# First-tile weight setup moved ahead of the layer-0 convolution, with smaller staging, DRAM-side band casts, piecewise final stores and reloads, and a reordered attention plan

A Trainium2 kernel in raw Bass for eight cores, reviewed for correctness before it was run.

## The reference

~~~python
import math
import jax, jax.numpy as jnp
from jax import lax
import numpy as np
D_MODEL = 1024
BATCH = 8
SEQ = 4096
DEPTH = 2
D_MIX = D_MODEL
D_A = D_MIX // 2
D_B = D_MIX - D_A
GROUP_DIM = 64
K_A = 3
K_B = 31
N_MEM = 256
N_XHEADS = 4
XHEAD_DIM = D_MODEL // N_XHEADS
D_FF = 4 * D_MODEL
D_IN = 3 * D_A + 2 * D_B
EPS = 1e-6
kernel_name = "hybrid_shortconv_conformer_memxattn"
def rms_norm(x, g):
    x32 = x.astype(jnp.float32)
    y = x32 * lax.rsqrt(jnp.mean(x32 * x32, axis=-1, keepdims=True) + EPS)
    return (y * g.astype(jnp.float32)).astype(x.dtype)
def layer_norm(x, g, b):
    x32 = x.astype(jnp.float32)
    mu = jnp.mean(x32, axis=-1, keepdims=True)
    var = jnp.mean(jnp.square(x32 - mu), axis=-1, keepdims=True)
    y = (x32 - mu) * lax.rsqrt(var + EPS)
    return (y * g.astype(jnp.float32) + b.astype(jnp.float32)).astype(x.dtype)
def causal_dwconv(x, w):
    k, c = w.shape
    return lax.conv_general_dilated(
        x, w.reshape(k, 1, c).astype(x.dtype),
        window_strides=(1,), padding=[(k - 1, 0)],
        dimension_numbers=("NWC", "WIO", "NWC"),
        feature_group_count=c)
def mixer_block(u, w_in, conv_a_w, conv_b_w, conv_b_bias, ln_b_g, ln_b_b, w_out):
    z = jnp.einsum("bsd,de->bse", u, w_in)
    b_a, c_a, h_a, v_b, g_b = jnp.split(
        z, [D_A, 2 * D_A, 3 * D_A, 3 * D_A + D_B], axis=-1)
    y_a = b_a * causal_dwconv(c_a * h_a, conv_a_w)
    glu = v_b * jax.nn.sigmoid(g_b)
    cb = causal_dwconv(glu, conv_b_w) + conv_b_bias.astype(glu.dtype)
    y_b = jax.nn.silu(layer_norm(cb, ln_b_g, ln_b_b))
    y = jnp.concatenate([y_a, y_b], axis=-1)
    return jnp.einsum("bse,ed->bsd", y, w_out)
def memory_cross_attention(q_in, m, w_q, w_kv, w_xo):
    b, s, _ = q_in.shape
    q = jnp.einsum("bsd,de->bse", q_in, w_q).reshape(b, s, N_XHEADS, XHEAD_DIM)
    kv = jnp.einsum("bmd,de->bme", m, w_kv)
    k, v = jnp.split(kv, 2, axis=-1)
    k = k.reshape(b, N_MEM, N_XHEADS, XHEAD_DIM)
    v = v.reshape(b, N_MEM, N_XHEADS, XHEAD_DIM)
    scores = jnp.einsum("bshd,bmhd->bhsm", q, k).astype(jnp.float32) * (1.0 / math.sqrt(XHEAD_DIM))
    p = jax.nn.softmax(scores, axis=-1).astype(v.dtype)
    o = jnp.einsum("bhsm,bmhd->bshd", p, v).reshape(b, s, D_MODEL)
    return jnp.einsum("bse,ed->bsd", o, w_xo)
def sqrelu_mlp(u, w_up, w_down):
    h = jnp.square(jax.nn.relu(jnp.einsum("bsd,df->bsf", u, w_up)))
    return jnp.einsum("bsf,fd->bsd", h, w_down)
def setup_inputs(seed: int = 0) -> dict:
    key = jax.random.key(seed)
    ks = jax.random.split(key, 20)
    f32 = jnp.float32
    def nrm(k, shape, scale):
        return jax.random.normal(k, shape, f32) * scale
    def gain(k, shape):
        return 1.0 + 0.02 * jax.random.normal(k, shape, f32)
    res_scale = (2.0 * DEPTH) ** -0.5
    return {
        "x": nrm(ks[0], (BATCH, SEQ, D_MODEL), 1.0),
        "mem": nrm(ks[1], (BATCH, N_MEM, D_MODEL), 1.0),
        "norm_mix_g": gain(ks[2], (DEPTH, D_MODEL)),
        "w_in": nrm(ks[3], (DEPTH, D_MODEL, D_IN), D_MODEL ** -0.5),
        "conv_a_w": nrm(ks[4], (DEPTH, K_A, D_A), K_A ** -0.5),
        "conv_b_w": nrm(ks[5], (DEPTH, K_B, D_B), K_B ** -0.5),
        "conv_b_bias": nrm(ks[6], (DEPTH, D_B), 0.02),
        "ln_b_g": gain(ks[7], (DEPTH, D_B)),
        "ln_b_b": nrm(ks[8], (DEPTH, D_B), 0.02),
        "w_out": nrm(ks[9], (DEPTH, D_MIX, D_MODEL), D_MIX ** -0.5 * res_scale),
        "norm_x_g": gain(ks[10], (DEPTH, D_MODEL)),
        "norm_mem_g": gain(ks[11], (DEPTH, D_MODEL)),
        "w_q": nrm(ks[12], (DEPTH, D_MODEL, D_MODEL), D_MODEL ** -0.5),
        "w_kv": nrm(ks[13], (DEPTH, D_MODEL, 2 * D_MODEL), D_MODEL ** -0.5),
        "w_xo": nrm(ks[14], (DEPTH, D_MODEL, D_MODEL), D_MODEL ** -0.5 * res_scale),
        "norm_ffn_g": gain(ks[15], (DEPTH, D_MODEL)),
        "w_up": nrm(ks[16], (DEPTH, D_MODEL, D_FF), D_MODEL ** -0.5),
        "w_down": nrm(ks[17], (DEPTH, D_FF, D_MODEL), D_FF ** -0.5 * res_scale),
        "final_g": gain(ks[18], (D_MODEL,)),
    }
def reference(x, mem, norm_mix_g, w_in, conv_a_w, conv_b_w, conv_b_bias, ln_b_g, ln_b_b, w_out,
              norm_x_g, norm_mem_g, w_q, w_kv, w_xo, norm_ffn_g, w_up, w_down, final_g):
    h = x
    for l in range(DEPTH):
        u = rms_norm(h, norm_mix_g[l])
        h = h + mixer_block(u, w_in[l], conv_a_w[l], conv_b_w[l], conv_b_bias[l],
                            ln_b_g[l], ln_b_b[l], w_out[l])
        q_in = rms_norm(h, norm_x_g[l])
        m = rms_norm(mem, norm_mem_g[l])
        h = h + memory_cross_attention(q_in, m, w_q[l], w_kv[l], w_xo[l])
        h = h + sqrelu_mlp(rms_norm(h, norm_ffn_g[l]), w_up[l], w_down[l])
    return rms_norm(h, final_g)
~~~

## The kernel before

This version passed the check below.

Parts that the change does not touch are left out, as marked.

~~~python
from contextlib import ExitStack
from collections import deque
import numpy as np
import concourse.bass as bass
import concourse.mybir as mybir
from concourse.bass_utils import run_bass_kernel_spmd
F32 = mybir.dt.float32
BF16 = mybir.dt.bfloat16
ALU = mybir.AluOpType
AF = mybir.ActivationFunctionType
AX = mybir.AxisListType
D = 1024
SEQ = 4096
NB = 8
NMEM = 256
DEPTH = 2
T = 512
NS = 2
TT = NS * T
EPS = 1e-6
KB = 31
KA = 3
PH = 4
TAU = T // PH
CW = NS * TAU
NM = 9
HM = NM - 1
NG = 16
RING = 10
SLOT = 2 * NM * 128
GRAN = {"sb": 64, "ps": 2048, "wbf": 1}
C_G, C_V, C_C, C_H, C_B = 0, 2, 4, 6, 8
C_OUT = 10
C_UP = 14
C_DN = 30
C_K = 46
C_VP = 50
C_QT = 54
C_XO = 58
NW_L = 62
W_CONV = 0
W_AQ = 8
W_VW = 12
NWB_L = 16
V_MIX, V_X, V_FFN, V_MEM, V_CA, V_CBB, V_LNG, V_LNB = 0, 8, 16, 24, 32, 44, 60, 76
NV_L = 92
V_FINAL = DEPTH * NV_L
V_EPS = V_FINAL + 8
V_EPSQ = V_FINAL + 9
NV = V_FINAL + 10
class Ref:
    __slots__ = ("ap", "space", "lo", "hi", "quads", "ivs")
    def __init__(self, ap, space, lo, hi, quads=(0, 1, 2, 3), ivs=None):
        self.ap, self.space, self.lo, self.hi, self.quads, self.ivs = ap, space, lo, hi, quads, ivs
    def grans(self):
# ... lines 56 to 60 left out
class Buf:
    def __init__(self, arena, off, nelem, dt, stride=T):
        self.off, self.n, self.dt, self.stride = off, nelem, dt, stride
        self.esz = 4 if dt == F32 else 2
        assert off % 4 == 0 and (nelem * self.esz) % 4 == 0
        w = arena[:, off // 4:(off + nelem * self.esz) // 4]
        self.full = w if dt == F32 else w.bitcast(BF16)
    def ref(self, ap, lo, hi, quads=(0, 1, 2, 3)):
        return Ref(ap, "sb", self.off + lo * self.esz, self.off + hi * self.esz, quads)
    def refs(self, ap, ivs, quads=(0, 1, 2, 3)):
        iv = [(self.off + a * self.esz, self.off + b * self.esz) for a, b in ivs]
        return Ref(ap, "sb", iv[0][0], iv[-1][1], quads, iv)
    def r(self, lo=0, hi=None):
        hi = self.n if hi is None else hi
        return self.ref(self.full[:, lo:hi], lo, hi)
    def c(self, j, a=0, b=None):
        b = self.stride if b is None else b
        return self.r(j * self.stride + a, j * self.stride + b)
    def r3(self, j0, j1, a=0, b=None):
        b = self.stride if b is None else b
        ap = self.full[:, j0 * self.stride:j1 * self.stride].rearrange("p (c t) -> p c t", t=self.stride)[:, :, a:b]
        return self.refs(ap, [(j * self.stride + a, j * self.stride + b) for j in range(j0, j1)])
class Sched:
    ENGS = ("pe", "act", "dve", "pool", "sp")
    def __init__(self, esem):
# ... lines 86 to 89 left out
        self.g = {}
    def _needs(self, eng, reads, writes, is_dma):
        needs = {}
        def need(tok):
# ... lines 94 to 119 left out
    def _push(self, eng, needs, emit, sem, amt):
# ... lines 121 to 126 left out
        self.streams[eng].append((waits, emit, sem, amt))
    def _note(self, tok, reads, writes):
        for w in writes:
            for g in w.grans():
                self.g[g] = [tok, {}]
        for r in reads:
            for g in r.grans():
# ... lines 134 to 137 left out
                st[1][tok[0].name] = tok
    def op(self, eng, emit, reads=(), writes=(), dma_sem=None):
        is_dma = dma_sem is not None
        needs, need = self._needs(eng, reads, writes, is_dma)
# ... lines 142 to 175 left out
def build_nc(ntiles=SEQ // TT, nlayers=DEPTH):
    nc = bass.Bass("TRN2", target_bir_lowering=False)
    xT = nc.dram_tensor("xT", [D, SEQ], F32, kind="ExternalInput").ap()
    memT = nc.dram_tensor("memT", [D, NMEM], F32, kind="ExternalInput").ap()
    wts = nc.dram_tensor("wts", [DEPTH * NW_L, 128, 2048], F32, kind="ExternalInput").ap()
    vecs = nc.dram_tensor("vecs", [128, NV], F32, kind="ExternalInput").ap()
    bands = nc.dram_tensor("bands", [(DEPTH - 1) * 8, 128, SLOT], F32, kind="ExternalInput").ap()
    taps = nc.dram_tensor("taps", [128, NG * NM * PH], F32, kind="ExternalInput").ap()
    cst = nc.dram_tensor("cst", [128, 128 + 128 + 32], F32, kind="ExternalInput").ap()
    outT = nc.dram_tensor("outT", [D, SEQ], F32, kind="ExternalOutput").ap()
    wbf = nc.dram_tensor("wbf", [DEPTH * NWB_L, 128, SLOT], BF16, kind="Internal").ap()
    xT3 = xT.rearrange("(c p) t -> p c t", p=128)
    outT3 = outT.rearrange("(c p) t -> p c t", p=128)
    memT3 = memT.rearrange("(c p) t -> p c t", p=128)
    es = ExitStack()
    with es:
        ARENA_BYTES = 212800
        arena_t = es.enter_context(nc.sbuf_tensor("arena", [128, ARENA_BYTES // 4], F32))
        arena = arena_t[:, :]
        psums = [es.enter_context(nc.psum_tensor(f"ps{i}", [128, 512], F32)) for i in range(8)]
        sem = {}
        names = ["pe", "act", "dve", "pool", "spq", "misc", "xs0", "xs1", "xh0", "xh1", "o0", "o1", "st0", "st1", "mm0", "mm1"]
        names += [f"xa{i}" for i in range(8)]
        names += [f"w{i}" for i in range(RING)] + [f"wc{i}" for i in range(RING)]
        names += [f"si{i}{j}" for i in range(4) for j in range(2)]
        names += [f"so{i}{j}{k}" for i in range(4) for j in range(2) for k in range(NS)]
        names += [f"oc{i}{j}" for i in range(NS) for j in range(4)]
        for n in names:
            sem[n] = es.enter_context(nc.semaphore(n))
        S = Sched({"pe": sem["pe"], "act": sem["act"], "dve": sem["dve"], "pool": sem["pool"], "sp": sem["spq"]})
        off = [0]
        def alloc(nelem, dt, stride=T):
            esz = 4 if dt == F32 else 2
# ... lines 209 to 230 left out
        RA = [alloc(T, F32) for _ in range(NS)]
        RB = [alloc(T, F32) for _ in range(NS)]
        RC = [alloc(T, F32) for _ in range(NS)]
# ... lines 234 to 249 left out
        ln_v = alloc(CW, F32, CW)
        assert off[0] <= glc.off
        yb = Buf(arena, glc.off, NG * CW, BF16, CW)
        off[0] = U0
        PT = alloc(8 * TT, BF16, TT)
        pn = [alloc(4 * 512, BF16, 512) for _ in range(3)]
        smalls = [alloc(8, F32, 1) for _ in range(8)]
        stgA1 = alloc(4 * 2048, BF16, 2048)
        stgW1 = alloc(4 * 2048, BF16, 2048)
        assert off[0] <= U1
        off[0] = U0
        hid = alloc(32 * TT, BF16, TT)
        assert off[0] <= U1
        off[0] = U1
        stgA = [Buf(arena, U0, 4 * 2048, BF16, 2048), stgA1]
        stgW = [Buf(arena, U0 + 16384, 4 * 2048, BF16, 2048), stgW1]
        assert U0 + 32768 <= chb[0].off
        cstf = Buf(arena, ycat.off, 288, F32, 32)
        tapb = Buf(arena, ycat.off + 2048, NG * NM * PH, F32, NM * PH)
        memf = [Buf(arena, b.off, 4 * NMEM, F32, NMEM) for b in (acc[0], RC[0])]
        rmem = Buf(arena, accb[0].off, NMEM, F32)
        memn = [Buf(arena, X0 + 4096 * l, 8 * NMEM, BF16, NMEM) for l in range(DEPTH)]
        kvt = [Buf(arena, SQ0 + 2048 * i, 4 * NMEM, BF16, NMEM) for i in range(2)]
        off[0] = U1
        vref = vec.r()
        eps_ref = vec.r(V_EPS, V_EPS + 1)
        epsq_ref = vec.r(V_EPSQ, V_EPSQ + 1)
        cnt = {"ps": 0, "aux": 0, "tmp": 0, "sq": 0, "chb": 0, "touch": 0, "st": 0, "alt": 0}
        def rot(name, items):
            i = cnt[name] % len(items)
            cnt[name] += 1
# ... lines 281 to 302 left out
        def tick():
            tick_no[0] += 1
            tasks[:] = [t for t in tasks if t in young or step(t)]
            young.clear()
            while pending and pending[0][0] <= tick_no[0]:
                pending.pop(0)[1].run()
            if bg:
                bg.popleft()()
            if builds and tick_no[0] > 6 and tick_no[0] % 2:
                builds.popleft()()
        def spawn(task):
            if step(task):
                tasks.append(task)
                young.add(task)
        def finish_tasks():
            while tasks:
                tasks[:] = [t for t in tasks if step(t)]
        def later(n, fn):
            lz = Later(fn)
            pending.append((tick_no[0] + n, lz))
            pending.sort(key=lambda x: x[0])
            return lz
        def drain_bg():
            while bg:
                bg.popleft()()
        seq = []
        wb_ready = set()
        def w_id(l, c):
            return ("f", l * NW_L + c)
        def b_id(l, c):
            return ("b", l * NWB_L + c)
        def conv_id(ti, l, i):
            if ti:
                return b_id(l, W_CONV + i)
            return ("c", (l - 1) * 8 + i) if l else ("d", i)
        builds = deque()
        built = set()
        def band_build(i, slot):
            st3 = slot.full.rearrange("p (k q) -> p k q", q=32)
            nk = 2 * NM * PH
            e3 = cstf.full[:, 256:288].unsqueeze(1).to_broadcast([128, nk, 32])
            w3_ = tapb.full[:, i * nk:(i + 1) * nk].unsqueeze(2).to_broadcast([128, nk, 32])
            S.op("dve", lambda e: e.tensor_tensor(out=st3, in0=e3, in1=w3_, op=ALU.mult),
                 reads=[cstf.r(), tapb.r()], writes=[slot.r()])
            built.add(i)
        def setup_order(l):
            o = []
            pend_q = []
            for hd in range(4):
                o += [w_id(l, C_K + hd), w_id(l, C_VP + hd)]
                if hd > 0:
                    o += [w_id(l, C_QT + hd - 1), w_id(l, C_XO + hd - 1)]
            return o + [w_id(l, C_QT + 3), w_id(l, C_XO + 3)]
        for ti in range(ntiles):
            for l in range(nlayers):
                for jp in range(2):
                    seq += [w_id(l, C_G + jp), w_id(l, C_V + jp), w_id(l, C_C + jp), w_id(l, C_H + jp)]
                seq += [conv_id(ti, l, i) for i in range(8)]
                seq += [w_id(l, C_B), w_id(l, C_B + 1)]
                if ti == 0 and l == 0:
                    seq += setup_order(0)
                seq += [w_id(l, C_OUT + i) for i in range(4)]
                seq += [b_id(l, W_AQ + i) for i in range(4)]
                seq += [b_id(l, W_VW + i) for i in range(4)]
                if ti == 0 and l == 0 and nlayers > 1:
                    seq += setup_order(1)
                seq += [w_id(l, C_UP + i) for i in range(16)]
                seq += [w_id(l, C_DN + i) for i in range(16)]
        ring = {"pos": 0, "loaded": 0, "freed": 0}
        def ring_pump():
            while ring["loaded"] < min(len(seq), ring["freed"] + RING):
                i = ring["loaded"]
                kind, cid = seq[i]
                slot = slots[i % RING]
                if kind == "d":
                    builds.append(lambda cid=cid, slot=slot: band_build(cid, slot))
                elif kind != "b":
                    n, src = (SLOT, bands[cid]) if kind == "c" else (2048, wts[cid])
                    S.op("pool", lambda e, o=slot.full[:, 0:n], s=src: e.dma_start(out=o, in_=s),
                         reads=[h[1].r()] if 2 <= i < RING else [], writes=[slot.r(0, n)], dma_sem=sem[f"wc{i % RING}"])
                else:
                    if cid not in wb_ready:
                        return
                    n = SLOT if cid % NWB_L < W_AQ else 2048
                    S.op("sp", lambda e, o=slot.full[:, 0:n], s=wbf[cid][:, 0:n]: e.dma_start(out=o, in_=s),
                         reads=[Ref(None, "wbf", cid, cid + 1)], writes=[slot.r(0, n)], dma_sem=sem[f"w{i % RING}"])
                ring["loaded"] += 1
        def ring_get(key):
            p = ring["pos"]
            assert seq[p] == key, (p, seq[p], key)
            ring_pump()
            assert ring["loaded"] > p
            while key[0] == "d" and key[1] not in built:
                builds.popleft()()
            ring["pos"] = p + 1
            return slots[p % RING]
        def ring_free(n):
            ring["freed"] += n
            assert ring["freed"] <= ring["pos"]
            ring_pump()
        def wb_store(cid, src):
            n = src.ap.shape[1]
            S.op("sp", lambda e, o=wbf[cid][:, 0:n], s=src.ap: e.dma_start(out=o, in_=s),
                 reads=[src], writes=[Ref(None, "wbf", cid, cid + 1)], dma_sem=sem[f"st{rot('st', range(2))}"])
            wb_ready.add(cid)
        def mm(ps, pairs, reads, first=True, last=True):
            def emit(e, ps=ps, pairs=pairs):
                n = len(pairs)
                ins = None
                for i, (l_, r_) in enumerate(pairs):
                    ins = e.matmul(ps.ap, lhsT=l_, rhs=r_, start=(first and i == 0), stop=(last and i == n - 1))
                return ins
            S.op("pe", emit, reads=reads, writes=[ps])
        def act(out, in_, func, scale=1.0, bias=None, extra_reads=(), accum=None):
            def emit(e):
# ... lines 418 to 432 left out
        def stt(eng, out, a, s, b, op0, op1, extra_reads=()):
            S.op(eng, lambda e: e.scalar_tensor_tensor(out=out.ap, in0=a.ap, scalar=s, in1=b.ap, op0=op0, op1=op1),
                 reads=[a, b] + list(extra_reads), writes=[out])
        def copy(eng, out, a):
            S.op(eng, lambda e: e.tensor_copy(out=out.ap, in_=a.ap), reads=[a], writes=[out])
        def memset(eng, out, val):
# ... lines 439 to 452 left out
        def part(b, k, s):
            return b.c(k, s * T, (s + 1) * T)
        def wk(slot, n):
            return slot.full[:, 0:2048].rearrange("p (k c) -> p k c", c=n)
        def mm_split(ps, pairs, slot_refs, rs, cuts):
            for a, b in zip((0,) + cuts, cuts + (8,)):
                mm(ps, pairs[a:b], slot_refs + rs[a:b], first=(a == 0), last=(b == 8))
        def grp(slot, jj, src, s, view=part, cuts=()):
            tick()
            ps = next_ps()
# ... lines 463 to 466 left out
        class Rms:
            def __init__(self, acc_, accb_):
                self.n, self.done, self.acc, self.accb = 0, 0, acc_, accb_
            def add(self, src, *more, lag=1):
                self.n += 1
                n = self.n
# ... lines 473 to 562 left out
        def mem_norm():
# ... lines 564 to 570 left out
            act(rmem.r(), rmem.r(), AF.Exp, scale=-0.5)
        def mem_apply(l, c0):
            for c in range(c0, c0 + 4):
                stt("dve", memn[l].c(c), memf[c // 4].c(c % 4), vcol(l * NV_L + V_MEM + c), rmem.r(), ALU.mult, ALU.mult,
                    extra_reads=[vref])
        for cs in ((0, 1, 2), (3, 4, 5), (6, 7)):
            bg.append(lambda cs=cs: [first_use(1, c) for c in cs])
        bg.append(lambda: (copy("dve", identb.r(), cstf.r(0, 128)), copy("dve", bones.r(), cstf.r(128, 256))))
        for i in range(4):
            bg.append(lambda i=i: mem_sq(i))
        bg.append(lambda: None)
        bg.append(mem_norm)
        for l in range(nlayers):
            for c0 in (0, 4):
                bg.append(lambda l=l, c0=c0: mem_apply(l, c0))
        def setup(l):
            finish_tasks()
            stA, stW = stgA[l], stgW[l]
            def kv(hd):
                for w, which in ((C_K, 0), (C_VP, 1)):
                    slot = ring_get(w_id(l, w + hd))
                    w3 = wk(slot, 256)
                    ps = next_ps()
                    for eb in range(2):
                        mm(sub(ps, eb * 256, eb * 256 + 256),
                           [(w3[:, k, eb * 128:(eb + 1) * 128], memn[l].full[:, k * NMEM:(k + 1) * NMEM]) for k in range(8)],
                           [slot.r(0, 2048), memn[l].r()])
                    copy("dve", kvt[hd % 2].r(which * 512, which * 512 + 512), ps)
                    ring_free(1)
            def prod(hd):
                b = kvt[hd % 2]
                slot = ring_get(w_id(l, C_QT + hd))
                w3 = wk(slot, 1024)
                for dp in range(4):
                    ps = next_ps()
                    for dd in range(2):
                        db = dp * 2 + dd
                        mm(sub(ps, dd * 256, dd * 256 + 256),
                           [(w3[:, eb, db * 128:(db + 1) * 128], b.full[:, eb * 256:(eb + 1) * 256]) for eb in range(2)],
                           [slot.r(0, 2048), b.r(0, 512)])
                    kh, d4 = (dp * 2) // 4, (dp * 2) % 4
                    base, hc = ((hd // 2) * 2 + kh) * 2048 + d4 * 512, (hd % 2) * 256
                    o = stA.ref(stA.full[:, base:base + 1024].rearrange("p (k c) -> p k c", c=512)[:, :, hc:hc + 256], base, base + 1024)
                    i_ = Ref(ps.ap.rearrange("p (k c) -> p k c", c=256), "ps", ps.lo, ps.hi)
                    if dp % 2:
                        copy("dve", o, i_)
                    else:
                        act(o, i_, AF.Copy)
                ring_free(1)
                slot = ring_get(w_id(l, C_XO + hd))
                w3 = wk(slot, 1024)
                for mc in range(2):
                    for dh in range(2):
                        ps = next_ps()
                        mm(ps, [(b.full[:, 512 + eb * 256 + mc * 128:512 + eb * 256 + (mc + 1) * 128],
                                 w3[:, eb, dh * 512:(dh + 1) * 512]) for eb in range(2)],
                           [slot.r(0, 2048), b.r(512, 1024)])
                        k = hd * 2 + mc
                        base = dh * 4096 + k * 256
                        o = stW.ref(stW.full[:, dh * 4096:(dh + 1) * 4096].rearrange("p (i r) -> p i r", r=2048)[:, :, k * 256:(k + 1) * 256],
                                    base, base + 2048 + 256)
                        i_ = Ref(ps.ap.rearrange("p (i c) -> p i c", c=256), "ps", ps.lo, ps.hi)
                        if dh:
                            copy("dve", o, i_)
                        else:
                            act(o, i_, AF.Copy)
                ring_free(1)
                if hd % 2:
                    for i in range(2):
                        wb_store(l * NWB_L + W_AQ + hd - 1 + i, stA.c(hd - 1 + i))
            for hd in range(4):
                kv(hd)
                if hd > 0:
                    prod(hd - 1)
            prod(3)
            for i in range(4):
                wb_store(l * NWB_L + W_VW + i, stW.c(i))
        def mixer(l, ti, lz, bgwork):
            vb = l * NV_L
            wa = vb + V_CA
            def gv_part(jp):
                sg = ring_get(w_id(l, C_G + jp))
                sv = ring_get(w_id(l, C_V + jp))
                for s in range(NS):
                    gates = []
                    for jj in range(2):
                        psg = grp(sg, jj, xg, s)
                        lz[s].run()
                        t = tmp()
                        tt("dve", t.r(), psg, RA[s].r(), ALU.mult)
# ... lines 661 to 699 left out
            for a in range(4):
                for half, eng in enumerate(("sp", "pool")):
                    items = []
                    for q in (2 * half, 2 * half + 1):
                        i_ = glu.full[a * 32:(a + 1) * 32, :].rearrange("p (j q t) -> p j q t", j=4, q=PH)[:, :, q, :]
                        o = glc.full[q * 32:(q + 1) * 32, 4 * a * glc.stride:(4 * a + 4) * glc.stride]
                        o = o.rearrange("p (g t) -> p g t", t=glc.stride)[:, :, HM:HM + CW]
                        items.append((lambda e, o=o, i_=i_: e.dma_start(out=o, in_=i_),
                                      [glu.ref(None, 0, 4 * TT, (a,))],
                                      [glc.ref(None, 4 * a * glc.stride, (4 * a + 4) * glc.stride, (q,))]))
                    S.dma_group(eng, items, sem[f"si{a}{half}"])
            ch_part(1)
            def conv_evac(cc, ps):
                for gg in range(2):
                    g = 2 * cc + gg
                    act(cb.c(g), sub(ps, gg * CW, (gg + 1) * CW), AF.Identity, bias=vcol(vb + V_CBB + g), extra_reads=[vref])
                pair = cb.r(2 * cc * CW, (2 * cc + 2) * CW)
                sq = ln_q if cc == 0 else tmp()
                act(sq.r(), pair, AF.Square)
                yield
                if cc == 1:
                    tt("dve", ln_s.r(), cb.r(0, 2 * CW), pair, ALU.add)
                elif cc > 1:
                    tt("dve", (ln_sb if cc == 7 else ln_s).r(), ln_s.r(), pair, ALU.add)
                if cc > 0:
                    tt("dve", (ln_qb if cc == 7 else ln_q).r(), ln_q.r(), sq.r(), ALU.add)
            for cc in range(8):
                tick()
                slot = ring_get(conv_id(ti, l, cc))
                if ti == 0:
                    wb_store(l * NWB_L + W_CONV + cc, slot.r())
                ps = next_ps()
                for gg in range(2):
                    g = 2 * cc + gg
                    g0 = g * glc.stride
                    mm(sub(ps, gg * CW, (gg + 1) * CW),
                       [(slot.full[:, (gg * NM + m) * 128:(gg * NM + m + 1) * 128], glc.full[:, g0 + HM - m:g0 + HM - m + CW]) for m in range(NM)],
                       [slot.r(), glc.c(g)])
                ring_free(1)
                spawn(conv_evac(cc, ps))
            copy("dve", gluh[l].r3(0, NG), glc.r3(0, NG, CW, CW + HM))
            def bc(b, s):
                return Ref(b.full[:, s * TAU:(s + 1) * TAU].unsqueeze(1).to_broadcast([128, 4, TAU]), "sb",
                           b.off + s * TAU * 4, b.off + (s + 1) * TAU * 4)
            def silu_out(a, s):
# ... lines 745 to 786 left out
            def await_ln(s):
                while s not in ln_done:
                    assert tasks
                    tasks[:] = [t for t in tasks if step(t)]
            spawn(ln_task())
            sb_ = [ring_get(w_id(l, C_B)), ring_get(w_id(l, C_B + 1))]
            for s in range(NS):
                for j in range(4):
                    psb = grp(sb_[j // 2], j % 2, xg, s)
                    tt("dve", phased(ycat, j, s), ps4(psb), p4(cva[s * 4 + j]), ALU.mult)
            ring_free(2)
            bgwork()
            return await_ln
        def attend(l, await_ln):
            vb = l * NV_L
            ok = [ring_get(w_id(l, C_OUT + i)) for i in range(4)]
            ak, vk = [], []
            rmo = [Rms(acc[s], accb[s]) for s in range(NS)]
            rmx = [Rms(acc[s], accb[s]) for s in range(NS)]
            pnr, ndone, tok_done, out = {}, {}, set(), [None] * NS
            def out_half(s, ms):
                pss = [next_ps() for _ in ms]
                rs = [phased(ycat, k, s) for k in range(8)]
                for kh in range(2):
                    if kh:
                        await_ln(s)
# ... lines 813 to 834 left out
            def Sc(s, i):
# ... lines 836 to 842 left out
                P = pnr[(hp, s)]
# ... lines 844 to 873 left out
            def Tr(s, i):
# ... lines 875 to 878 left out
                P = pnr[(hp, s)]
# ... lines 880 to 885 left out
                if hm % 2:
                    copy("dve", o, ps)
                else:
                    act(o, ps, AF.Copy)
            out_half(0, (0, 1, 2, 3, 4, 5))
            for m in range(6, 8):
                O(0, m)
            plan = [(O, 1, 0), (O, 1, 1), (O, 1, 2), (Sc, 0, 0), (O, 1, 3), (Sc, 0, 1), (O, 1, 4), (Sc, 0, 2), (O, 1, 5), (Sc, 0, 3),
                    (O, 1, 6), (Sc, 0, 4), (O, 1, 7), (Sc, 0, 5), (Tr, 0, 0), (Tr, 0, 1), (Sc, 0, 6), (Tr, 0, 2),
                    (Sc, 0, 7), (Tr, 0, 3), (Sc, 1, 0), (Sc, 1, 1), (Tr, 0, 4), (Tr, 0, 5), (Sc, 1, 2), (Tr, 0, 6), (Tr, 0, 7),
                    (Sc, 1, 3), (X, 0, 0), (Sc, 1, 4), (X, 0, 1), (Tr, 1, 0), (Sc, 1, 5), (X, 0, 2), (Tr, 1, 1), (Sc, 1, 6),
                    (X, 0, 3), (Tr, 1, 2), (Sc, 1, 7), (X, 0, 4), (Tr, 1, 3), (X, 0, 5), (Tr, 1, 4), (Tr, 1, 5), (X, 0, 6),
                    (Tr, 1, 6), (Tr, 1, 7), (X, 0, 7)] + [(X, 1, m) for m in range(8)]
            for f, s, i in plan:
                f(s, i)
            return out
        def ffn_up(l):
            for cc in range(8):
                sl = [ring_get(w_id(l, C_UP + 2 * cc)), ring_get(w_id(l, C_UP + 2 * cc + 1))]
                for s in range(NS):
                    for j in range(4):
# ... lines 907 to 910 left out
                ring_free(2)
        def ffn_down(l, lz, gnext, fin):
            rm = [Rms(acc[s], accb[s]) for s in range(NS)]
            out = [None] * NS
            for m in range(8):
                sl = [ring_get(w_id(l, C_DN + 2 * m)), ring_get(w_id(l, C_DN + 2 * m + 1))]
                for s in range(NS):
                    ps = next_ps()
                    for q in range(4):
                        tick()
                        w3 = wk(sl[q // 2], 128)
                        mm(ps, [(w3[:, k % 16, :], hid.full[:, k * TT + s * T:k * TT + (s + 1) * T]) for k in range(8 * q, 8 * q + 8)],
                           [sl[q // 2].r(0, 2048)] + [hid.c(k, s * T, (s + 1) * T) for k in range(8 * q, 8 * q + 8)],
                           first=(q == 0), last=(q == 3))
                    lz[s].run()
                    spawn(resid_task(s, m, ps, gnext, rm[s], RC[s]))
                    if m == 7:
                        out[s] = later(4, lambda s=s: fin(s, rm[s]))
                ring_free(2)
            return out
        def final_store(ti, s):
            t0 = ti * TT + s * T
            S.op("sp", lambda e: e.dma_start(out=outT3[:, :, t0:t0 + T], in_=h[s].r3(0, 8).ap),
                 reads=[h[s].r()], dma_sem=sem[f"o{s}"])
            if ti + 1 < ntiles:
                n0 = (ti + 1) * TT + s * T
                S.op("sp", lambda e: e.dma_start(out=h[s].r3(0, 8).ap, in_=xT3[:, :, n0:n0 + T]),
                     writes=[h[s].r()], dma_sem=sem[f"xh{s}"])
        def final_last(ti, s, c0, c1):
            t0 = ti * TT + s * T
            for c in range(c0, c1):
                stt("dve", h[s].c(c), h[s].c(c), vcol(V_FINAL + c), RC[s].r(), ALU.mult, ALU.mult, extra_reads=[vref])
                if c % 2:
                    S.op("sp", lambda e, c=c: e.dma_start(out=outT3[:, c - 1:c + 1, t0:t0 + T], in_=h[s].r3(c - 1, c + 1).ap),
                         reads=[h[s].r3(c - 1, c + 1)], dma_sem=sem[f"oc{s}{c // 2}"])
        def final_apply(ti, s):
            def one(c):
                stt("dve", h[s].c(c), h[s].c(c), vcol(V_FINAL + c), RC[s].r(), ALU.mult, ALU.mult, extra_reads=[vref])
            for c in range(8):
                bg.append(lambda c=c: one(c))
            bg.append(lambda: final_store(ti, s))
        lz = first_lz
        for ti in range(ntiles):
            for l in range(nlayers):
                last = l == nlayers - 1
                vb = l * NV_L
                def early(ti=ti, l=l):
                    if ti == 0 and l == 0:
                        setup(0)
                await_ln = mixer(l, ti, lz, early)
                lz = attend(l, await_ln)
                if ti == 0 and l == 0 and nlayers > 1:
                    setup(1)
                ffn_up(l)
                if not last:
                    lz = ffn_down(l, lz, (l + 1) * NV_L + V_MIX, lambda s, r: r.chan(RA[s], RB[s]))
                else:
                    nxt = None
                    if ti + 1 < ntiles:
                        rmn = [Rms(RA[s], RBb[s]) for s in range(NS)]
                        bg.append(lambda ti=ti: stage_load(ti + 1, 0))
                        bg.append(lambda ti=ti: stage_load(ti + 1, 1))
                        for _ in range(4):
                            bg.append(lambda: None)
                        for c in range(8):
                            bg.append(lambda c=c, rmn=rmn: stage_use(c, rmn))
                            if c + 2 < 8:
                                bg.append(lambda ti=ti, c=c: stage_load(ti + 1, c + 2))
# ... lines 979 to 988 left out
                    def fin(s, r, ti=ti):
                        r.chan(RC[s], None)
                        if nxt is not None:
                            final_apply(ti, s)
                    lz = ffn_down(l, lz, None, fin)
                    if nxt is not None:
                        assert len(nxt) == NS
                        lz = nxt
                    else:
                        lz[0].run()
                        final_last(ti, 0, 0, 2)
                        finish_tasks()
                        final_last(ti, 0, 2, 8)
                        lz[1].run()
                        final_last(ti, 1, 0, 8)
        drain_bg()
        S.wait_all("sp", [sem["o0"], sem["o1"]] + [sem[f"oc{i}{j}"] for i in range(NS) for j in range(4)])
        with nc.Block() as block:
            @block.tensor
            def _(e):
                S.emit("pe", e)
            @block.scalar
            def _(e):
# ... lines 1012 to 1016 left out
            def _(e):
                S.emit("pool", e)
            @block.sync
            def _(e):
                S.emit("sp", e)
    return nc
def _cols(W, c0, n):
    k = W.shape[0] // 128
    return np.ascontiguousarray(W[:, c0:c0 + n].reshape(k, 128, n).transpose(1, 0, 2)).reshape(128, k * n)
def _pack(inp):
    wts = np.empty((DEPTH * NW_L, 128, 2048), np.float32)
    vecs = np.zeros((128, NV), np.float32)
    bands = np.zeros((DEPTH - 1, 8, 128, 2, NM, 128), np.float32)
    taps = np.zeros((128, NG, NM, PH), np.float32)
    cst = np.zeros((128, 288), np.float32)
    def fm(v):
        v = np.asarray(v, np.float32)
        return v.reshape(-1, 128).T
    def grouped(v):
        v = np.asarray(v, np.float32).reshape(4, 4, 32)
        return np.tile(v.transpose(2, 1, 0).reshape(32, NG), (PH, 1))
    for l in range(DEPTH):
        b = l * NW_L
        win = np.asarray(inp["w_in"][l])
        for base, c0 in ((C_G, 2048), (C_V, 1536), (C_C, 512), (C_H, 1024), (C_B, 0)):
            for i in range(2):
# ... lines 1043 to 1068 left out
        vecs[:, v + V_LNB:v + V_LNB + NG] = grouped(inp["ln_b_b"][l])
        wc = np.asarray(inp["conv_b_w"][l], np.float32).reshape(KB, 4, 4, 32)
        ch = np.arange(32)
        for g in range(NG):
            for m in range(NM):
                for p in range(PH):
                    for q in range(PH):
                        lag = PH * m + q - p
                        if 0 <= lag < KB:
                            w = wc[KB - 1 - lag, g % 4, g // 4]
                            if l == 0:
                                taps[p * 32 + ch, g, m, q] = w
                            else:
                                bands[l - 1, g // 2, p * 32 + ch, g % 2, m, q * 32 + ch] = w
    vecs[:, V_FINAL:V_FINAL + 8] = fm(inp["final_g"])
    vecs[:, V_EPS] = EPS
    vecs[:, V_EPSQ] = 256.0 * EPS
    cst[:, 0:128] = np.eye(128, dtype=np.float32)
    cst[:, 128:256] = np.kron(np.eye(PH, dtype=np.float32), np.ones((32, 32), np.float32))
    cst[:, 256:288] = np.tile(np.eye(32, dtype=np.float32), (PH, 1))
    return wts, vecs, bands.reshape((DEPTH - 1) * 8, 128, SLOT), taps.reshape(128, -1), cst
def run(inp, ntiles=SEQ // TT, nlayers=DEPTH, cores=NB, trace=False):
    wts, vecs, bands, taps, cst = _pack(inp)
    x = np.asarray(inp["x"], np.float32)
    mem = np.asarray(inp["mem"], np.float32)
    nc = build_nc(ntiles, nlayers)
    in_maps = []
    for b in range(cores):
        xp = x[b].reshape(SEQ // T, TAU, PH, D).transpose(3, 0, 2, 1).reshape(D, SEQ)
        in_maps.append({"xT": np.ascontiguousarray(xp), "memT": np.ascontiguousarray(mem[b].T),
                        "wts": wts, "vecs": vecs, "bands": bands, "taps": taps, "cst": cst})
    res = run_bass_kernel_spmd(nc, in_maps, core_ids=list(range(cores)), trace=trace)
    out = []
# ... lines 1102 to 1109 left out
~~~

## The change

The layer-0 memory-attention setup now runs between the gated projections and the Conformer convolution. The tensor engine can then work on it while the diagonal conv bands are built and the GLU shuffle DMAs land. Folded weights are staged per head in two 8 KiB halves and stored to `wbf` piece by piece. The bf16 conv bands come from background fp32-to-bf16 DRAM casts instead of stores out of ring slots. Final stores and next-tile reloads are split into channel pairs, and a few score and transpose steps trade places.

~~~diff
--- before.py
+++ after.py
@@ -178,9 +178,9 @@
     xT = nc.dram_tensor("xT", [D, SEQ], F32, kind="ExternalInput").ap()
     memT = nc.dram_tensor("memT", [D, NMEM], F32, kind="ExternalInput").ap()
     wts = nc.dram_tensor("wts", [DEPTH * NW_L, 128, 2048], F32, kind="ExternalInput").ap()
     vecs = nc.dram_tensor("vecs", [128, NV], F32, kind="ExternalInput").ap()
-    bands = nc.dram_tensor("bands", [(DEPTH - 1) * 8, 128, SLOT], F32, kind="ExternalInput").ap()
+    bands = nc.dram_tensor("bands", [DEPTH * 8, 128, SLOT], F32, kind="ExternalInput").ap()
     taps = nc.dram_tensor("taps", [128, NG * NM * PH], F32, kind="ExternalInput").ap()
     cst = nc.dram_tensor("cst", [128, 128 + 128 + 32], F32, kind="ExternalInput").ap()
     outT = nc.dram_tensor("outT", [D, SEQ], F32, kind="ExternalOutput").ap()
     wbf = nc.dram_tensor("wbf", [DEPTH * NWB_L, 128, SLOT], BF16, kind="Internal").ap()
@@ -193,9 +193,10 @@
         arena_t = es.enter_context(nc.sbuf_tensor("arena", [128, ARENA_BYTES // 4], F32))
         arena = arena_t[:, :]
         psums = [es.enter_context(nc.psum_tensor(f"ps{i}", [128, 512], F32)) for i in range(8)]
         sem = {}
-        names = ["pe", "act", "dve", "pool", "spq", "misc", "xs0", "xs1", "xh0", "xh1", "o0", "o1", "st0", "st1", "mm0", "mm1"]
+        names = ["pe", "act", "dve", "pool", "spq", "misc", "xs0", "xs1", "st0", "st1", "mm0", "mm1"]
+        names += [f"bc{i}" for i in range(8)] + ["sa00", "sa01", "sa10", "sa11", "sw0", "sw1"]
         names += [f"xa{i}" for i in range(8)]
         names += [f"w{i}" for i in range(RING)] + [f"wc{i}" for i in range(RING)]
         names += [f"si{i}{j}" for i in range(4) for j in range(2)]
         names += [f"so{i}{j}{k}" for i in range(4) for j in range(2) for k in range(NS)]
@@ -253,18 +254,15 @@
         off[0] = U0
         PT = alloc(8 * TT, BF16, TT)
         pn = [alloc(4 * 512, BF16, 512) for _ in range(3)]
         smalls = [alloc(8, F32, 1) for _ in range(8)]
-        stgA1 = alloc(4 * 2048, BF16, 2048)
-        stgW1 = alloc(4 * 2048, BF16, 2048)
+        stg1 = alloc(8 * 1024, BF16, 1024)
         assert off[0] <= U1
         off[0] = U0
         hid = alloc(32 * TT, BF16, TT)
         assert off[0] <= U1
         off[0] = U1
-        stgA = [Buf(arena, U0, 4 * 2048, BF16, 2048), stgA1]
-        stgW = [Buf(arena, U0 + 16384, 4 * 2048, BF16, 2048), stgW1]
-        assert U0 + 32768 <= chb[0].off
+        stg = [cb.off, stg1.off]
         cstf = Buf(arena, ycat.off, 288, F32, 32)
         tapb = Buf(arena, ycat.off + 2048, NG * NM * PH, F32, NM * PH)
         memf = [Buf(arena, b.off, 4 * NMEM, F32, NMEM) for b in (acc[0], RC[0])]
         rmem = Buf(arena, accb[0].off, NMEM, F32)
@@ -307,9 +305,9 @@
             while pending and pending[0][0] <= tick_no[0]:
                 pending.pop(0)[1].run()
             if bg:
                 bg.popleft()()
-            if builds and tick_no[0] > 6 and tick_no[0] % 2:
+            if builds:
                 builds.popleft()()
         def spawn(task):
             if step(task):
                 tasks.append(task)
@@ -331,11 +329,9 @@
             return ("f", l * NW_L + c)
         def b_id(l, c):
             return ("b", l * NWB_L + c)
         def conv_id(ti, l, i):
-            if ti:
-                return b_id(l, W_CONV + i)
-            return ("c", (l - 1) * 8 + i) if l else ("d", i)
+            return b_id(l, W_CONV + i) if ti or l else ("d", i)
         builds = deque()
         built = set()
         def band_build(i, slot):
             st3 = slot.full.rearrange("p (k q) -> p k q", q=32)
@@ -356,12 +352,12 @@
         for ti in range(ntiles):
             for l in range(nlayers):
                 for jp in range(2):
                     seq += [w_id(l, C_G + jp), w_id(l, C_V + jp), w_id(l, C_C + jp), w_id(l, C_H + jp)]
+                if ti == 0 and l == 0:
+                    seq += setup_order(0)
                 seq += [conv_id(ti, l, i) for i in range(8)]
                 seq += [w_id(l, C_B), w_id(l, C_B + 1)]
-                if ti == 0 and l == 0:
-                    seq += setup_order(0)
                 seq += [w_id(l, C_OUT + i) for i in range(4)]
                 seq += [b_id(l, W_AQ + i) for i in range(4)]
                 seq += [b_id(l, W_VW + i) for i in range(4)]
                 if ti == 0 and l == 0 and nlayers > 1:
@@ -376,17 +372,17 @@
                 slot = slots[i % RING]
                 if kind == "d":
                     builds.append(lambda cid=cid, slot=slot: band_build(cid, slot))
                 elif kind != "b":
-                    n, src = (SLOT, bands[cid]) if kind == "c" else (2048, wts[cid])
-                    S.op("pool", lambda e, o=slot.full[:, 0:n], s=src: e.dma_start(out=o, in_=s),
+                    n = 2048
+                    S.op("pool", lambda e, o=slot.full[:, 0:n], s=wts[cid]: e.dma_start(out=o, in_=s),
                          reads=[h[1].r()] if 2 <= i < RING else [], writes=[slot.r(0, n)], dma_sem=sem[f"wc{i % RING}"])
                 else:
                     if cid not in wb_ready:
                         return
                     n = SLOT if cid % NWB_L < W_AQ else 2048
                     S.op("sp", lambda e, o=slot.full[:, 0:n], s=wbf[cid][:, 0:n]: e.dma_start(out=o, in_=s),
-                         reads=[Ref(None, "wbf", cid, cid + 1)], writes=[slot.r(0, n)], dma_sem=sem[f"w{i % RING}"])
+                         reads=[piece(cid, 0, 4)], writes=[slot.r(0, n)], dma_sem=sem[f"w{i % RING}"])
                 ring["loaded"] += 1
         def ring_get(key):
             p = ring["pos"]
             assert seq[p] == key, (p, seq[p], key)
@@ -399,12 +395,12 @@
         def ring_free(n):
             ring["freed"] += n
             assert ring["freed"] <= ring["pos"]
             ring_pump()
-        def wb_store(cid, src):
-            n = src.ap.shape[1]
-            S.op("sp", lambda e, o=wbf[cid][:, 0:n], s=src.ap: e.dma_start(out=o, in_=s),
-                 reads=[src], writes=[Ref(None, "wbf", cid, cid + 1)], dma_sem=sem[f"st{rot('st', range(2))}"])
+        def band_cast(l, i):
+            cid = l * NWB_L + W_CONV + i
+            S.op("pool", lambda e: e.dma_start(out=wbf[cid], in_=bands[l * 8 + i]),
+                 writes=[piece(cid, 0, 4)], dma_sem=sem[f"bc{i}"])
             wb_ready.add(cid)
         def mm(ps, pairs, reads, first=True, last=True):
             def emit(e, ps=ps, pairs=pairs):
                 n = len(pairs)
@@ -582,13 +578,16 @@
         bg.append(mem_norm)
         for l in range(nlayers):
             for c0 in (0, 4):
                 bg.append(lambda l=l, c0=c0: mem_apply(l, c0))
+        def piece(cid, p, n=1):
+            return Ref(None, "wbf", cid * 4 + p, cid * 4 + p + n)
         def setup(l):
             finish_tasks()
-            stA, stW = stgA[l], stgW[l]
             def kv(hd):
                 for w, which in ((C_K, 0), (C_VP, 1)):
+                    if l == 0:
+                        tick()
                     slot = ring_get(w_id(l, w + hd))
                     w3 = wk(slot, 256)
                     ps = next_ps()
                     for eb in range(2):
@@ -598,8 +597,12 @@
                     copy("dve", kvt[hd % 2].r(which * 512, which * 512 + 512), ps)
                     ring_free(1)
             def prod(hd):
                 b = kvt[hd % 2]
+                stA = Buf(arena, stg[l] + 8192 * (hd % 2), 2048, BF16, 1024)
+                stW = Buf(arena, stg[l] + 8192 * (hd % 2) + 4096, 2048, BF16, 512)
+                if l == 0:
+                    tick()
                 slot = ring_get(w_id(l, C_QT + hd))
                 w3 = wk(slot, 1024)
                 for dp in range(4):
                     ps = next_ps()
@@ -607,46 +610,55 @@
                         db = dp * 2 + dd
                         mm(sub(ps, dd * 256, dd * 256 + 256),
                            [(w3[:, eb, db * 128:(db + 1) * 128], b.full[:, eb * 256:(eb + 1) * 256]) for eb in range(2)],
                            [slot.r(0, 2048), b.r(0, 512)])
-                    kh, d4 = (dp * 2) // 4, (dp * 2) % 4
-                    base, hc = ((hd // 2) * 2 + kh) * 2048 + d4 * 512, (hd % 2) * 256
-                    o = stA.ref(stA.full[:, base:base + 1024].rearrange("p (k c) -> p k c", c=512)[:, :, hc:hc + 256], base, base + 1024)
-                    i_ = Ref(ps.ap.rearrange("p (k c) -> p k c", c=256), "ps", ps.lo, ps.hi)
+                    o = stA.r(dp * 512, dp * 512 + 512)
                     if dp % 2:
-                        copy("dve", o, i_)
+                        copy("dve", o, ps)
                     else:
-                        act(o, i_, AF.Copy)
+                        act(o, ps, AF.Copy)
                 ring_free(1)
+                if l == 0:
+                    tick()
                 slot = ring_get(w_id(l, C_XO + hd))
                 w3 = wk(slot, 1024)
                 for mc in range(2):
                     for dh in range(2):
                         ps = next_ps()
                         mm(ps, [(b.full[:, 512 + eb * 256 + mc * 128:512 + eb * 256 + (mc + 1) * 128],
                                  w3[:, eb, dh * 512:(dh + 1) * 512]) for eb in range(2)],
                            [slot.r(0, 2048), b.r(512, 1024)])
-                        k = hd * 2 + mc
-                        base = dh * 4096 + k * 256
-                        o = stW.ref(stW.full[:, dh * 4096:(dh + 1) * 4096].rearrange("p (i r) -> p i r", r=2048)[:, :, k * 256:(k + 1) * 256],
-                                    base, base + 2048 + 256)
+                        o = stW.full[:, dh * 1024:(dh + 1) * 1024].rearrange("p (i r) -> p i r", r=512)[:, :, mc * 256:(mc + 1) * 256]
+                        o = stW.refs(o, [(dh * 1024 + i * 512 + mc * 256, dh * 1024 + i * 512 + (mc + 1) * 256) for i in range(2)])
                         i_ = Ref(ps.ap.rearrange("p (i c) -> p i c", c=256), "ps", ps.lo, ps.hi)
                         if dh:
                             copy("dve", o, i_)
                         else:
                             act(o, i_, AF.Copy)
                 ring_free(1)
-                if hd % 2:
-                    for i in range(2):
-                        wb_store(l * NWB_L + W_AQ + hd - 1 + i, stA.c(hd - 1 + i))
+                hc = (hd % 2) * 256
+                for kh in range(2):
+                    cid = l * NWB_L + W_AQ + (hd // 2) * 2 + kh
+                    o = wbf[cid][:, 0:2048].rearrange("p (k c) -> p k c", c=512)[:, :, hc:hc + 256]
+                    i_ = stA.full[:, kh * 1024:(kh + 1) * 1024].rearrange("p (k c) -> p k c", c=256)
+                    S.op("sp", lambda e, o=o, i_=i_: e.dma_start(out=o, in_=i_), reads=[stA.c(kh)],
+                         writes=[piece(cid, hd % 2)], dma_sem=sem[f"sa{hd % 2}{kh}"])
+                    if hd % 2:
+                        wb_ready.add(cid)
+                c0 = l * NWB_L + W_VW
+                o = wbf[c0:c0 + 4, :, hd * 512:(hd + 1) * 512].rearrange("c p n -> p c n")
+                i_ = stW.full.rearrange("p (c n) -> p c n", n=512)
+                S.op("sp", lambda e, o=o, i_=i_: e.dma_start(out=o, in_=i_), reads=[stW.r()],
+                     writes=[piece(c0 + i, hd) for i in range(4)], dma_sem=sem[f"sw{hd % 2}"])
+                if hd == 3:
+                    for i in range(4):
+                        wb_ready.add(c0 + i)
             for hd in range(4):
                 kv(hd)
                 if hd > 0:
                     prod(hd - 1)
             prod(3)
-            for i in range(4):
-                wb_store(l * NWB_L + W_VW + i, stW.c(i))
-        def mixer(l, ti, lz, bgwork):
+        def mixer(l, ti, lz, early):
             vb = l * NV_L
             wa = vb + V_CA
             def gv_part(jp):
                 sg = ring_get(w_id(l, C_G + jp))
@@ -708,8 +720,9 @@
                                       [glu.ref(None, 0, 4 * TT, (a,))],
                                       [glc.ref(None, 4 * a * glc.stride, (4 * a + 4) * glc.stride, (q,))]))
                     S.dma_group(eng, items, sem[f"si{a}{half}"])
             ch_part(1)
+            early()
             def conv_evac(cc, ps):
                 for gg in range(2):
                     g = 2 * cc + gg
                     act(cb.c(g), sub(ps, gg * CW, (gg + 1) * CW), AF.Identity, bias=vcol(vb + V_CBB + g), extra_reads=[vref])
@@ -725,10 +738,8 @@
                     tt("dve", (ln_qb if cc == 7 else ln_q).r(), ln_q.r(), sq.r(), ALU.add)
             for cc in range(8):
                 tick()
                 slot = ring_get(conv_id(ti, l, cc))
-                if ti == 0:
-                    wb_store(l * NWB_L + W_CONV + cc, slot.r())
                 ps = next_ps()
                 for gg in range(2):
                     g = 2 * cc + gg
                     g0 = g * glc.stride
@@ -794,9 +805,8 @@
                 for j in range(4):
                     psb = grp(sb_[j // 2], j % 2, xg, s)
                     tt("dve", phased(ycat, j, s), ps4(psb), p4(cva[s * 4 + j]), ALU.mult)
             ring_free(2)
-            bgwork()
             return await_ln
         def attend(l, await_ln):
             vb = l * NV_L
             ok = [ring_get(w_id(l, C_OUT + i)) for i in range(4)]
@@ -891,10 +901,10 @@
             for m in range(6, 8):
                 O(0, m)
             plan = [(O, 1, 0), (O, 1, 1), (O, 1, 2), (Sc, 0, 0), (O, 1, 3), (Sc, 0, 1), (O, 1, 4), (Sc, 0, 2), (O, 1, 5), (Sc, 0, 3),
                     (O, 1, 6), (Sc, 0, 4), (O, 1, 7), (Sc, 0, 5), (Tr, 0, 0), (Tr, 0, 1), (Sc, 0, 6), (Tr, 0, 2),
-                    (Sc, 0, 7), (Tr, 0, 3), (Sc, 1, 0), (Sc, 1, 1), (Tr, 0, 4), (Tr, 0, 5), (Sc, 1, 2), (Tr, 0, 6), (Tr, 0, 7),
-                    (Sc, 1, 3), (X, 0, 0), (Sc, 1, 4), (X, 0, 1), (Tr, 1, 0), (Sc, 1, 5), (X, 0, 2), (Tr, 1, 1), (Sc, 1, 6),
+                    (Sc, 0, 7), (Sc, 1, 0), (Tr, 0, 3), (Sc, 1, 1), (Sc, 1, 2), (Tr, 0, 4), (Tr, 0, 5), (Tr, 0, 6),
+                    (Sc, 1, 3), (Tr, 0, 7), (X, 0, 0), (Sc, 1, 4), (X, 0, 1), (Tr, 1, 0), (Sc, 1, 5), (X, 0, 2), (Tr, 1, 1), (Sc, 1, 6),
                     (X, 0, 3), (Tr, 1, 2), (Sc, 1, 7), (X, 0, 4), (Tr, 1, 3), (X, 0, 5), (Tr, 1, 4), (Tr, 1, 5), (X, 0, 6),
                     (Tr, 1, 6), (Tr, 1, 7), (X, 0, 7)] + [(X, 1, m) for m in range(8)]
             for f, s, i in plan:
                 f(s, i)
@@ -927,16 +937,16 @@
                     if m == 7:
                         out[s] = later(4, lambda s=s: fin(s, rm[s]))
                 ring_free(2)
             return out
-        def final_store(ti, s):
+        def final_store(ti, s, i):
             t0 = ti * TT + s * T
-            S.op("sp", lambda e: e.dma_start(out=outT3[:, :, t0:t0 + T], in_=h[s].r3(0, 8).ap),
-                 reads=[h[s].r()], dma_sem=sem[f"o{s}"])
-            if ti + 1 < ntiles:
-                n0 = (ti + 1) * TT + s * T
-                S.op("sp", lambda e: e.dma_start(out=h[s].r3(0, 8).ap, in_=xT3[:, :, n0:n0 + T]),
-                     writes=[h[s].r()], dma_sem=sem[f"xh{s}"])
+            S.op("sp", lambda e: e.dma_start(out=outT3[:, 2 * i:2 * i + 2, t0:t0 + T], in_=h[s].r3(2 * i, 2 * i + 2).ap),
+                 reads=[h[s].r3(2 * i, 2 * i + 2)], dma_sem=sem[f"oc{s}{i}"])
+        def reload(ti, s, i):
+            n0 = (ti + 1) * TT + s * T
+            S.op("sp", lambda e: e.dma_start(out=h[s].r3(2 * i, 2 * i + 2).ap, in_=xT3[:, 2 * i:2 * i + 2, n0:n0 + T]),
+                 writes=[h[s].r3(2 * i, 2 * i + 2)], dma_sem=sem[f"xa{s * 4 + i}"])
         def final_last(ti, s, c0, c1):
             t0 = ti * TT + s * T
             for c in range(c0, c1):
                 stt("dve", h[s].c(c), h[s].c(c), vcol(V_FINAL + c), RC[s].r(), ALU.mult, ALU.mult, extra_reads=[vref])
@@ -945,11 +955,20 @@
                          reads=[h[s].r3(c - 1, c + 1)], dma_sem=sem[f"oc{s}{c // 2}"])
         def final_apply(ti, s):
             def one(c):
                 stt("dve", h[s].c(c), h[s].c(c), vcol(V_FINAL + c), RC[s].r(), ALU.mult, ALU.mult, extra_reads=[vref])
-            for c in range(8):
-                bg.append(lambda c=c: one(c))
-            bg.append(lambda: final_store(ti, s))
+            def pair(i):
+                one(2 * i)
+                one(2 * i + 1)
+                final_store(ti, s, i)
+            for i in range(4):
+                bg.append(lambda i=i: pair(i))
+                if i % 2:
+                    bg.append(lambda: None)
+            if s == NS - 1:
+                for z in range(NS):
+                    for i in range(4):
+                        bg.append(lambda z=z, i=i: reload(ti, z, i))
         lz = first_lz
         for ti in range(ntiles):
             for l in range(nlayers):
                 last = l == nlayers - 1
@@ -960,8 +979,13 @@
                 await_ln = mixer(l, ti, lz, early)
                 lz = attend(l, await_ln)
                 if ti == 0 and l == 0 and nlayers > 1:
                     setup(1)
+                if ti == 0 and ntiles * nlayers > 1:
+                    for i in range(8):
+                        bg.append(lambda l=l, i=i: band_cast((l + 1) % nlayers, i))
+                        for _ in range(7):
+                            bg.append(lambda: None)
                 ffn_up(l)
                 if not last:
                     lz = ffn_down(l, lz, (l + 1) * NV_L + V_MIX, lambda s, r: r.chan(RA[s], RB[s]))
                 else:
@@ -1001,9 +1025,9 @@
                         final_last(ti, 0, 2, 8)
                         lz[1].run()
                         final_last(ti, 1, 0, 8)
         drain_bg()
-        S.wait_all("sp", [sem["o0"], sem["o1"]] + [sem[f"oc{i}{j}"] for i in range(NS) for j in range(4)])
+        S.wait_all("sp", [sem[f"oc{i}{j}"] for i in range(NS) for j in range(4)])
         with nc.Block() as block:
             @block.tensor
             def _(e):
                 S.emit("pe", e)
@@ -1025,9 +1049,9 @@
     return np.ascontiguousarray(W[:, c0:c0 + n].reshape(k, 128, n).transpose(1, 0, 2)).reshape(128, k * n)
 def _pack(inp):
     wts = np.empty((DEPTH * NW_L, 128, 2048), np.float32)
     vecs = np.zeros((128, NV), np.float32)
-    bands = np.zeros((DEPTH - 1, 8, 128, 2, NM, 128), np.float32)
+    bands = np.zeros((DEPTH, 8, 128, 2, NM, 128), np.float32)
     taps = np.zeros((128, NG, NM, PH), np.float32)
     cst = np.zeros((128, 288), np.float32)
     def fm(v):
         v = np.asarray(v, np.float32)
@@ -1077,17 +1101,16 @@
                         if 0 <= lag < KB:
                             w = wc[KB - 1 - lag, g % 4, g // 4]
                             if l == 0:
                                 taps[p * 32 + ch, g, m, q] = w
-                            else:
-                                bands[l - 1, g // 2, p * 32 + ch, g % 2, m, q * 32 + ch] = w
+                            bands[l, g // 2, p * 32 + ch, g % 2, m, q * 32 + ch] = w
     vecs[:, V_FINAL:V_FINAL + 8] = fm(inp["final_g"])
     vecs[:, V_EPS] = EPS
     vecs[:, V_EPSQ] = 256.0 * EPS
     cst[:, 0:128] = np.eye(128, dtype=np.float32)
     cst[:, 128:256] = np.kron(np.eye(PH, dtype=np.float32), np.ones((32, 32), np.float32))
     cst[:, 256:288] = np.tile(np.eye(32, dtype=np.float32), (PH, 1))
-    return wts, vecs, bands.reshape((DEPTH - 1) * 8, 128, SLOT), taps.reshape(128, -1), cst
+    return wts, vecs, bands.reshape(DEPTH * 8, 128, SLOT), taps.reshape(128, -1), cst
 def run(inp, ntiles=SEQ // TT, nlayers=DEPTH, cores=NB, trace=False):
     wts, vecs, bands, taps, cst = _pack(inp)
     x = np.asarray(inp["x"], np.float32)
     mem = np.asarray(inp["mem"], np.float32)
~~~

## The check

The check is the build for the chip, then a run in the instruction-level simulator with its race detector on. The run must end, and the outputs must be finite and agree with the reference within bounds. The ways it can end:

A. it passes
B. a data race: two accesses to the same memory (SBUF, PSUM or DRAM) that nothing orders, a PSUM bank conflict among them
C. a semaphore race: a wait that different increments can meet, or an increment or clear that is not ordered with a wait and can change what the wait sees
D. deadlock or hang: instructions wait on each other for ever, whether the build finds the cycle, the simulator stops, or the run times out
E. NaN or inf turns up in an output or on the way
F. wrong values: finite, but they differ from the reference by more than the check allows
G. a read of memory that was never written or still holds another tile's data, or an access out of bounds
H. the build refuses the kernel: no space, an operand or instruction that the hardware rules do not allow, or a check of the builder such as low-precision accumulation
I. the chip stops the program with an error

## The review, before the run

Scope: parts of `Sched`, the allocation lines and some task bodies are not shown. Where they matter, that is said.

**Ring order.** For tile 0, layer 0, `seq` starts with 8 projection slots, 16 of `setup_order(0)`, 8 "d", 2 `C_B`, 4 `C_OUT`, 4 AQ, 4 VW. `mixer` consumes them in that order, since `early()` sits between `ch_part(1)` and the conv loop. The "d" entries start at position 24, so they are queued once 15 slots are freed, inside setup. `ring_get` forces any unbuilt one. `cstf` and `tapb` lie in `ycat`, which is first written after the conv. Safe.

**Readiness of "b" entries.** AQ becomes ready when `hd % 2`, VW at `hd == 3`, both before position 38 is needed. The band casts add 8 × 8 = 64 background entries, and `ffn_up` has 8 × 2 × 4 = 64 groups with one tick each. The eighth cast is the 57th entry. Layer 1's conv entries start at position 102 and load only near the end of `ffn_down`. The `loaded > p` assertion holds, and later stage loads are not delayed.

**Layout.**
- `stA` column `kh*1024 + d4*256 + c` goes to `wbf[cid]` column `d4*512 + hc + c`, the same place as before.
- `stW` column `(dh*2+i)*512 + mc*256 + c` goes to chunk `dh*2+i`, column `hd*512 + mc*256 + c`, which equals the old `k*256` with `k = hd*2+mc`.
- All 2048 columns get written: 2 × 4 × 256 for AQ and 4 × 512 for VW.
- `bands[l, ...]` has the column formula that `band_build` reproduces, so layer 0 has the same weights on tile 0 and later.

**wbf ordering.** Every writer names `piece(cid, …)` and the reader takes `piece(cid, 0, 4)`, so a load waits for every partial store. AQ pieces 2 and 3 are never written. The tracker must tolerate an unwritten granule, and those lines are hidden.

**Staging, the least trusted place.** `stg[0] = cb.off` needs 16384 bytes, and the new code has no size assertion. Live at this point are, among others, `glc`, `cva`, `xg` and perhaps `glu` under its shuffle DMAs. `cb` cannot overlap `cva`, `glc` or `xg`, because the old conv wrote it while all three were live. An F32 `cb` is 16 × 256 × 4 = 16384 bytes, an exact fit. A bf16 `cb` would be 8192 bytes and the rest would land on its neighbour. Reuse of a half at `hd+2` is a byte-tracked WAR on the `sa`/`sw` stores, as is the later `cb` write by `conv_evac`.

**memn and kvt.** Setup now starts after 32 ticks. The visible background work, ending with four `mem_apply` calls, is 14 entries. `kvt` sits on the square buffers. `finish_tasks()` runs first, and the ticks inside setup should then run only band builds.

**Semaphores.** `sa`, `sw`, `bc`, `oc` and `xa` are reused. The old code rotated `st0`/`st1` over many stores and passed, and `op` receives `need` back from `_needs`; both suggest that a DMA waits for its predecessor on the same semaphore. `sa`/`sw` reuse is also ordered through the staging half. The second `bc{i}` cast follows Pool weight loads that wait on PE work past the layer-1 conv. Declared names cover every visible use, and the total is 86.

**Deadlock.** Visible waits point to work issued earlier in one global order.

**Cast DMA.** It is issued from `pool`. The Trainium skill's "DMA: Bandwidth & Descriptors" page ties dtype casts to the software path, so the queue is right. DRAM-to-DRAM is new here.

**Final stores and reloads.** Six entries per half plus eight reloads make 20. They finish well inside the next mixer's 48 ticks, before `attend` first touches `h`. Each reload follows its pair's store through tracked `h` ranges.

**Attention plan.** `Sc(1,0)` before `Tr(0,3)` needs three live `pn` buffers, and there are three. `Sc(1,4)` still follows `Tr(0,3)`, `X(0,0)` still follows `Tr(0,7)`, and no step is lost.

**Numerics.** A tap times 1.0 rounded to bf16 and a DMA cast of the same tap should agree well within any bound.

Chances: A 78%, B 5%, C 4%, D 2%, E 1%, F 4%, G 2%, H 3%, I 1%.

Forecast: A

## The result

The version passed the check. It also gave the right result on a Trainium2 chip.

## Which parts matter

Each of these was run through the same check:

- the change without its part at lines 311 to 388 (from `if builds and tick_no[0] > 6 and tick_no[0] % 2:`) of the kernel before: was refused by the build ("AssertionError: (8, ('d', 0), ('f', 46)) /   line 980, in early: setup(0) /   line 658, in setup: kv(hd)")

## Why

The run ended clean and the chip gave the right result. Only one place has a run that bears on it: the ring order.

**Ring order against call order.** `early()` now follows `ch_part(1)`, so setup takes its slots straight after the eight projection slots. `seq` must list `setup_order(0)` there, ahead of the conv entries, and the change does so. With the part from lines 311 to 388 left out, the build stopped in `early: setup(0)`, at `kv(hd)`, with `(8, ('d', 0), ('f', 46))`. Position 8 is the first after two trips of `jp` at four entries each. Entry `('d', 0)` is the first conv band, and key 46 is `C_K` for head 0. The check `assert seq[p] == key` turns this slip into a build refusal, not a wrong weight. That run says nothing separate about the other edits in the same part.

**`memn` ready before the earlier setup.** The matmuls in `kv` read `memn[l]`, so the `mem_apply` calls must be emitted first. `tick()` takes one `bg` entry each time. Three `first_use` groups, one copy pair, four `mem_sq`, one empty entry, `mem_norm` and four `mem_apply` make 14. The projections make 32 `grp` ticks (2 × 2 × 2 per part, four parts). An `early()` moved ahead of the projections, with its `seq` entries moved too, would read `memn` unwritten (not run).

**Staging.** A half is 2048 bf16 of `stA` (4096 bytes) and 2048 of `stW` (4096 bytes). Two halves fill 16384 bytes, which is the size of `stg1`. Head `hd + 2` rewrites the half of `hd`, and the stores carry `reads=[stA.c(kh)]` and `reads=[stW.r()]`, so the rewrite waits. A half step of 4096 would put head 1's `stA` on head 0's `stW`. The tracker would still order the accesses, but each store is emitted before the next head's writes, so the likely cost is waiting (not run).

**`wbf` in pieces.** Each chunk has four granules. Two heads fill an AQ chunk and four fill a VW chunk. The load declares `piece(cid, 0, 4)`, so it waits for every partial store. Keeping `Ref(None, "wbf", cid, cid + 1)` on the load would name other granules, and most loads would lose the tracker's own wait for their stores (not run). For AQ and VW chunks the add to `wb_ready` comes with the last head of the chunk, so no load is issued before the last store of its chunk is emitted.

**Band casts.** Eight casts with seven empty entries each make 64, and `ffn_up` has 64 ticks. Layer 1's conv entries begin at position 94 + 8 = 102. The first loads when `freed` reaches 93 or more, which is the last `ring_free(2)` of `ffn_down`. The cast is issued from `pool`; the Trainium skill's "DMA: Bandwidth & Descriptors" page allows a casting DMA only on the software path.

**Final stores and reloads.** The reloads of both halves are queued when `s == NS - 1`. This is right only if half 0's pairs are queued before. `later(4, ...)` for `s = 0` is due four ticks before that for `s = 1`, since four `tick()` calls lie between them, and `pending` is sorted by tick. Queued the other way round, a reload would overwrite `h[0]` before its final scaling (not run).

**Attention plan.** The moved tuples are the same set. Three `Sc` steps, `(Sc, 1, 0)`, `(Sc, 1, 2)` and `(Sc, 1, 3)`, now precede `Tr` steps that they used to follow. By the review's count `Sc(1,0)` ahead of `Tr(0,3)` needs three live `pn` buffers, and there are three; the lines that rotate them are not shown.

The evidence does not settle whether the `cb` range has room to spare, nor which of the edits saves time.

## On a chip

The version also gave the right result on a Trainium2 chip, but how many runs that covers is not stated. One simulator run shows one timing, while the skill's "DMA: Bandwidth & Descriptors" page says that nothing but a completion semaphore orders a DMA that reads what an earlier one wrote. The `wbf` loads after piecewise stores and casts therefore depend on the waits that `Sched` builds from `piece(cid, 0, 4)`.

## The review in hindsight

The forecast was right. The step that a run bears on is "`mixer` consumes them in that order, since `early()` sits between `ch_part(1)` and the conv loop". The run with lines 311 to 388 left out confirms that this pairing is needed: without that part, the build stops at position 8. The review could have added that `assert seq[p] == key` makes such a slip a build refusal.

The count of 14 background entries against 32 ticks, the column arithmetic for `stA` and `stW`, and the 64 entries against 64 ticks all hold.

One gap is real. "Each reload follows its pair's store through tracked `h` ranges" presumes that the store was emitted first. For half 0 this depends on `final_apply(ti, 0)` running before `final_apply(ti, 1)`, because all reloads are queued in the second call. The four ticks between the two `later(4, ...)` calls show it, and the review did not work that out.

## What to carry to other kernels

When a prefetch list drives a ring, moving a consumer means moving its entries in the list by the same amount. An assertion that compares the expected key with the list, as in `ring_get`, turns a mismatch into a build refusal, as the run with that part left out shows. When one store becomes several partial ones, check that the reader waits for all of them, since the completion of one partial store need not show that the others are complete.
